# A change to a kernel

A Trainium2 kernel in Tile. Each change is traced through the code before it is run; then its result is given, and at the end why.

## The inputs

From the reference program:

~~~python
D_MODEL = 1024
BATCH = 1
SEQ = 512
DEPTH = 4
DEC_BATCH = 1
DEC_SEQ = 64
PAST_LEN = 512
CHUNK = 64
N_MIXERS = 3
N_HEADS = 16
N_KV_HEADS = 4
HEAD_DIM = 64
GQA_GROUP = N_HEADS // N_KV_HEADS
WINDOW = 128
WIN_CHUNKS = WINDOW // CHUNK
NUM_BUCKETS = 32
MAX_DISTANCE = 128
CONV_WIDTH = 31
MIX_BLOCK = 128
CMLP_GROUPS = 4
CMLP_DIM = 2 * D_MODEL
D_FF = 2816
FFN_CONV_WIDTH = 3
N_ATTN_LAYERS = (DEPTH + 2) // 3
N_CONV_LAYERS = (DEPTH + 1) // 3
N_CMLP_LAYERS = DEPTH // 3
RMS_EPS = 1e-6
LN_EPS = 1e-5
kernel_name = 'hybrid_chunk_causal_streaming_encoder_step'
~~~

The reference program's inputs, by name, type and shape:

~~~text
x_prompt: float32 [1, 512, 1024]
x_sample: float32 [1, 64, 1024]
cache_attn_k: float32 [2, 1, 128, 4, 64]
cache_attn_v: float32 [2, 1, 128, 4, 64]
state_conv: float32 [1, 1, 30, 1024]
state_ffn_conv: float32 [4, 1, 2, 5632]
rel_bias_table: float32 [32, 16]
norm_gain: float32 [4, 4, 1024]
attn_w_qkv: float32 [2, 1024, 1536]
attn_b_qkv: float32 [2, 1536]
attn_w_o: float32 [2, 1024, 1024]
attn_b_o: float32 [2, 1024]
attn_sinks: float32 [2, 16]
conv_w_pw1: float32 [1, 1024, 2048]
conv_b_pw1: float32 [1, 2048]
conv_w_dw: float32 [1, 31, 1024]
conv_b_dw: float32 [1, 1024]
conv_ln_g: float32 [1, 1024]
conv_ln_b: float32 [1, 1024]
conv_w_pw2: float32 [1, 1024, 1024]
conv_b_pw2: float32 [1, 1024]
cmlp_w_in: float32 [1, 1024, 4096]
cmlp_b_in: float32 [1, 4096]
cmlp_ln_g: float32 [1, 2048]
cmlp_ln_b: float32 [1, 2048]
cmlp_w_s: float32 [1, 4, 128, 128]
cmlp_b_s: float32 [1, 4, 128]
cmlp_w_out: float32 [1, 2048, 1024]
cmlp_b_out: float32 [1, 1024]
ffn_w_up: float32 [4, 1024, 5632]
ffn_w_dw: float32 [4, 3, 5632]
ffn_b_dw: float32 [4, 5632]
ffn_w_down: float32 [4, 2816, 1024]
~~~

## The kernel

This version passes the check below. Parts that the changes do not touch are left out, as marked.

~~~python
from contextlib import ExitStack
import concourse.bass as bass
import concourse.tile as tile
from concourse import mybir
from concourse.masks import make_identity
from concourse._compat import with_exitstack
F32 = mybir.dt.float32
F32R = mybir.dt.float32r
I32 = mybir.dt.int32
AF = mybir.ActivationFunctionType
ALU = mybir.AluOpType
AX = mybir.AxisListType
PSUM = bass.MemoryType.PSUM
DRAM = bass.MemoryType.DRAM
P = 128
D = 1024
KD = 8
NT = 576
HALF = ((0, 256), (256, 320))
FF = 2816
NF = 22
NEG = -1.0e30
APART = 1
CPACKS = (5, 4, 4, 4, 4, 4, 3, 3)
CORDER = (
    "R0 H2 R08 y0 R1 y1 R2 t1 H2 t0 i1 h2 g1 y2 r1 i0 l2 b1 C1 l2 g0 h2 d1 r0 d1 b0 x2 v0 l2 v1 l2 d0 x2 d03 C0 d0 x2 d04 "
    "x2 d0 t2 d1 i2 g2 d1 e1 H3 t2 e1 d1 i2 g2 e1 d1 b2 H3 d1 e0 d1 h3 d1 e0 d12 e0 d1 h3 e0 d12 e0 l32 e1 C2 j0 l3 x3 j1 "
    "l3 d2 x3 d24 x3 t3 H4 d2 i3 d22 x3 d2 H4 d22 h4 d2 e2 l42 e2 d2 H5 h4 d2 e2 l42 e2 g3 H5 y5 t3 r2 h5 x4 j2 v2 l5 i3 l5 "
    "g3 H6 h5 x4 y3 y7 b3 l52 C3 r3 t4 x4 v3 d3 i4 g4 d33 x4 h6 d34 x5 H6 t4 d3 i4 g4 x5 d3 b4 C4 d32 h6 d3 e3 t5 d3 e3 i5 "
# ... lines 30 to 36 stand in the diff
    "m002 n00 i01 l10 S01 e00 S01 l10 x02 e00 m01 e00 m01 e00 t02 m01 f00 i02 m01 h11 n01 r00 a00 S02 g00 a00 e01 t02 S02 "
    "g00 x03 e01 m022 i02 l11 e01 m02 h12 m02 T00 n02 t03 S03 e01 l11 S03 f01 x03 m03 i03 m03 P00 r01 e02 m03 g01 m03 e02 "
    "n03 g01 e02 l12 e03 l12 V00 e03 x10 a012 o002 t03 e03 w00 i03 w00 e03 T01 t10 x10 f03 P01 r03 a03 i10 g03 a03 e02 g03 "
    "f02 h13 r02 a02 g02 a02 T03 l13 g02 T01 P03 t10 S04 P01 T03 l13 S05 i10 V01 m04 m05 P03 m05 T02 o01 m04 o01 S05 n04 "
    "T02 P02 w01 S06 w01 e04 m05 S06 P02 m05 x11 n05 e04 m062 f04 e05 r04 B02 e05 m062 e05 g04 V02 n06 e05 t11 f05 a04 e06 "
    "V03 r05 a05 o02 g05 a05 o02 T04 e06 x11 g05 w022 o032 P04 w03 e06 w03 e06 f06 O00 r06 T05 a06 g06 T04 a06 S07 P05 t11 "
    "g06 S07 P04 m07 S08 i11 T06 m07 i11 V04 m08 P06 V05 m07 T06 m07 o04 o05 S08 n07 o05 m08 o04 x12 P06 w052 e07 m08 e07 "
    "m08 n08 e07 w042 e07 V06 z00 f07 t12 e08 S09 r07 x12 a07 o06 g07 o06 m09 i12 w06 g07 e08 w06 m09 e08 n09 a07 e08 z00 "
    "f08 T07 e09 t12 x13 e09 r08 a08 f09 g08 i12 a08 B03 r09 P07 a09 O01 g08 T07 t13 g09 S102 P07 z01 T08 i13 T09 m10 V07 "
# ... lines 46 to 56 left out
BORDER = {
    "xf": (
# ... lines 59 to 61 left out
        "P0 j0 P2 r0 P0 r0 Z0 j05 P3 j0 P2 j0 P3 r02 J0 r05 P3 v0 R0 x0 Z3 q0 v1 s0 v2 P1 h0 x1 Z2 v3 s1 P1 n0 h1 Z1 x2 n1 "
        "U3 h2 U0 e0 s2 U3 x3 U0 U2 n2 s3 U1 v4 h3 U0 x4 U1 n3 U2 s4 v5 U1 h4 U0 v6 U2 n4 g0 v7 x5 U2 x6 U0 s5 U2 x7 h5 U3 "
        "e1 s6 U1 s7 U3 n5 h6 g0 h7 n6 U3 n7 o0 U1 U3 O0 U1 k02 U0 k02 U1 k02 U0 k02 U1 k0 K0 U0 M0 U2 U3 f0 U2 U3 U2 f1"
    ),
    "vf": (
# ... lines 67 to 69 left out
        "x0 P2 v1 s0 P1 P2 x1 h0 Z2 v2 q0 x2 h1 P1 Z1 n0 s1 n1 s2 U1 h2 e0 U2 U1 n2 U2 v3 U0 x3 U1 U0 v4 s3 U2 v5 h3 g0 x4 "
        "n3 h4 U0 x5 U3 s4 U1 n4 h5 U0 v6 s5 U1 x6 U0 v7 h6 U2 x7 U3 s6 n5 U2 s7 U3 n6 h7 U1 e1 g0 n7 U1 o0 U2 U1 O0 U0 k02 "
        "U3 k02 U0 k02 U3 k02 U0 k0 K0 U3 M0 U2 U3 f0 U2 U3 f1"
    ),
    "fv": (
# ... lines 75 to 77 left out
        "j0 B0 j02 P0 j0 P2 j0 P3 j02 P2 j0 P3 j0 P2 r0 J0 r06 Z3 r02 v0 x0 R0 v1 s0 P0 x1 Z0 q0 v2 h0 Z1 x2 s1 n0 h1 Z2 v3 "
        "h2 n1 s2 U3 e0 U0 U3 U0 x3 U2 e1 U1 s3 U2 h3 U1 n2 g0 n3 U0 v4 U3 x4 U0 v5 U3 s4 x5 U2 h4 U1 v6 s5 U2 n4 h5 U1 x6 "
        "U3 n5 s6 U0 v7 h6 U2 x7 U0 U3 n6 h7 U2 s7 U0 n7 U3 U0 U3 U1 g0 U1 o0 U2 U1 O0 U2 U1"
    ),
    "fm": (
# ... lines 83 to 85 left out
        "P3 j0 P0 j0 Z0 r02 j03 P3 j0 P2 j0 P3 j0 P2 r02 J0 r05 Z2 v0 x0 R0 v1 s0 x1 P1 h0 P3 Z3 v2 q0 x2 s1 P1 n0 h1 Z1 v3 "
        "h2 n1 U0 s2 U4 e0 U0 U4 x3 U1 U3 e1 s3 U1 U3 h3 g0 n2 n3 U1 v4 U4 U1 x4 U0 v5 s4 U4 x5 U0 h4 U5 v6 h5 U2 n4 U5 s5 "
        "U2 n5 U4 v7 U0 U1 x6 U0 x7 s6 U2 U1 h6 U2 h7 U5 n6 U2 s7 n7 U5 U1 g0 U1 o0 U5 U0 O0 U0 k0 U5 k02 U2 k02 U5 k02 U2 "
        "k0 U3 k0 K0 U3 M0 U2 U3 f0 U5 U3 U4 U3 U4 U3 U4 f1"
    ),
    "fa": (
# ... lines 92 to 94 left out
        "P0 j0 Z2 j05 B0 j02 P0 j0 Z0 r05 J0 r04 R0 v0 x0 P3 q0 P1 v1 P3 h0 P1 x1 Z1 s0 n0 h1 P3 v2 Z3 s1 n1 e0 U3 U1 x2 U0 "
        "U1 e1 s2 U0 h2 U4 v3 U2 n2 U4 U2 x3 U1 v4 s3 U0 x4 h3 U4 g0 v5 h4 n3 s4 U2 n4 U3 U0 x5 U2 v6 h5 U0 x6 U2 s5 n5 U1 "
        "s6 U4 v7 h6 U0 x7 U1 n6 U4 s7 U1 h7 g0 n7 U1 o0 U0 U1 O0 U0 k02 U2 k0 U3 k02 U2 k02 U3 k02 U2 K0 U3 M0 U4 U3 f0 U4 "
# ... lines 98 to 131 left out
):
    nc = tc.nc
    V, S, G, T = nc.vector, nc.scalar, nc.gpsimd, nc.tensor
# ... lines 135 to 142 left out
    sp = pool("small", 2)
# ... lines 144 to 149 left out
    def mm_tile(name):
        return mmp.tile([P, 512], F32, tag="mm", name=name)
    def ms_tile(name):
        return msp.tile([P, 512], F32, tag="ms", name=name)
    def h_tile(name, dt=F32R):
        return hp.tile([P, NT], dt, tag="h", name=name)
    def b_tile(name, shape, dt=F32):
        return bp.tile(shape, dt, tag="b", name=name)
    def u_tile(name, shape, dt=F32):
        return up.tile(shape, dt, tag="ub", name=name)
# ... lines 160 to 163 left out
    ident = cp.tile([P, P], F32, tag="ident", name="ident")
    make_identity(nc, ident)
    ident4 = cp.tile([P, 32], F32, tag="ident4", name="ident4")
    by_four = ident.rearrange("p (m s) -> p m s", s=4)
    G.tensor_tensor(ident4, by_four[:, :, 0], by_four[:, :, 1], ALU.add)
    for q in (2, 3):
        G.tensor_tensor(ident4, ident4, by_four[:, :, q], ALU.add)
    ones = cp.tile([P, P], F32, tag="ones", name="ones")
    G.memset(ones, 1.0)
    thirty2 = cp.tile([P, 1], F32, tag="thirty2", name="thirty2")
    G.memset(thirty2, 1.0 / 32)
    def columns(name, pieces, n, tile_pool=None, tag="ct", bufs=2):
        pt = ms_tile(f"{name}_ps")
        ct = (tile_pool or sp).tile([P, n], F32, tag=tag, bufs=bufs, name=name)
        at, group, used, stage = 0, [], 0, None
# ... lines 179 to 189 left out
        for a in starts:
# ... lines 191 to 199 left out
            T.transpose(pt[:, a : a + m], stage[:m], ident[:m, :m])
        S.copy(ct, pt[:, :n])
# ... lines 202 to 205 left out
    def staged(name, load, shape):
# ... lines 207 to 210 left out
        names = " ".join("abc"[: len(shape)])
# ... lines 212 to 217 left out
    def split_weights(stage, eng=V):
# ... lines 219 to 221 left out
        for a in range(0, n, WCUT):
            e = min(n, a + WCUT)
            S.copy(hi[:, a:e], st[:, a:e])
# ... lines 225 to 240 left out
    def mm3(ps, items, start=0, stop=None):
        n = len(items)
        for i in range(start, n if stop is None else stop):
# ... lines 244 to 247 left out
    def bank(name, m=P, n=512):
        made = []
        def get():
            if not made:
                made.append(mm_tile(name)[:m, :n])
            return made[0]
        return get
    class Product:
        def __init__(self, bank, items, w=0):
# ... lines 257 to 268 left out
    def finish(parts):
        for part in parts:
            if part:
                for product in part[0]:
                    product.all()
                part[1]()
    def rsqrt_steps(name, ps, n, scale, eps):
        def narrow(tag, dt=F32):
            return sp.tile([P, 5], dt, tag=f"rq_{tag}", name=f"{name}_{tag}")[:, :n]
        v, b = narrow("v"), narrow("b", I32)
        y = b.bitcast(F32)
        t, u, z, w, o, s1, s2 = (narrow(tag) for tag in ("t", "u", "z", "w", "o", "s1", "s2"))
        return o, [
            lambda: V.tensor_scalar(v, ps, scale, eps, ALU.mult, ALU.add),
            lambda: V.tensor_scalar(b, v.bitcast(I32), -0.5, 1597463007.0, ALU.mult, ALU.add),
            lambda: V.tensor_tensor(t, y, y, ALU.mult),
            lambda: V.scalar_tensor_tensor(u, t, -0.5 * 0.375, v, ALU.mult, ALU.mult),
            lambda: V.scalar_tensor_tensor(z, u, 1.5 * 0.375, y, ALU.add, ALU.mult),
            lambda: V.tensor_tensor(s1, z, z, ALU.mult),
            lambda: V.scalar_tensor_tensor(s2, s1, 1.0 / 0.375**2, v, ALU.mult, ALU.mult),
            lambda: V.scalar_tensor_tensor(w, s2, 10.0 / 3.0, s2, ALU.subtract, ALU.mult),
            lambda: V.scalar_tensor_tensor(o, w, 5.0, z, ALU.add, ALU.mult),
# ... lines 291 to 296 left out
    class RowSums:
        def __init__(self, name, hf, ps=None):
            self.ps, self.hf, self.first = ms_tile(f"{name}_c") if ps is None else ps, hf, True
        def add(self, parts, last, weight=None):
            columns = [(0, P, 0, 0), (0, P, 1, P)] + [(0, 64, 2, 256), (64, 64, 2, 192)] * self.hf
            ops = [(t, c) for t in parts for c in columns]
            for q, (t, (o, m, j, a)) in enumerate(ops):
                T.matmul(self.ps[o : o + m, j : j + 1], t[:, a : a + m], (ones if weight is None else weight)[:, :1], start=self.first, stop=(last and q >= len(ops) - 1 - self.hf))
                self.first = False
        def all(self, parts):
            self.add(parts, True)
            return self.ps[:, : 2 + self.hf]
    def spread(name, r, hf, ps=None, upper=False):
        ps = ms_tile(f"{name}_b") if ps is None else ps
        for j in range(2):
            T.matmul(ps[:, j * P : (j + 1) * P], r[:, j : j + 1].to_broadcast([P, P]), ident, start=True, stop=True)
        if hf == 1:
            a = 64 * upper
            T.matmul(ps[:, 256:320], r[a : a + 64, 2:3].to_broadcast([64, P]), ident[a : a + 64, a : a + 64], start=True, stop=True)
        return ps[:, : HALF[hf][1]]
    def half(t, hf):
        a, n = HALF[hf]
        return t[:, a : a + n]
    class Squares:
        def __init__(self, name, acc, hf, apart, new=w_tile):
            self.name, self.acc, self.hf, self.apart, self.new = name, half(acc, hf), hf, apart, new
            self.n, self.parts, self.rows = 0, [self.acc], None
        def add(self, src, eng=None):
            def square(q):
                if eng:
                    eng.tensor_tensor(q, src, src, ALU.mult)
                else:
                    S.activation(q, src, AF.Square)
            if self.n == 0:
                square(self.acc)
            else:
                q = self.new(f"{self.name}_sq{self.n}", [P, 320])[:, : HALF[self.hf][1]]
                square(q)
                if self.n < KD - self.apart:
                    G.tensor_tensor(self.acc, self.acc, q, ALU.add)
                else:
                    self.parts.append(q)
            self.n += 1
        def begin(self):
            self.rows = RowSums(self.name, self.hf)
            self.rows.add(self.parts[:-1], False)
            self.parts = self.parts[-1:]
        def sums(self):
# ... lines 345 to 349 left out
    class BankSums:
        def __init__(self, name, acc, hf, new, tag=ms_tile):
            self.name, self.acc, self.hf, self.new, self.tag = name, half(acc, hf), hf, new, tag
            self.n, self.parts, self.ps = 0, [], None
        def add(self, src):
            q = self.new(f"{self.name}_sq{self.n + len(self.parts)}", [P, 320])[:, : HALF[self.hf][1]]
            S.activation(q, src, AF.Square)
            self.parts.append(q)
        def flush(self):
            if self.ps is None:
                self.ps = self.tag(f"{self.name}_c")
            for q in self.parts:
                g = 32 * (self.n % 4)
                T.matmul(self.ps[g : g + 32, : HALF[self.hf][1]], ones[:, :32], q, start=(self.n < 4), stop=(self.n >= 4))
                self.n += 1
            self.parts = []
        def copy(self):
            S.copy(self.acc, self.ps[:, : HALF[self.hf][1]])
        def sums(self):
            rows = RowSums(self.name, self.hf, self.ps)
            rows.add([self.acc], True, thirty2)
            return self.ps[:, : 2 + self.hf]
    x = [xp.tile([P, NT], F32, tag=f"x{t}", name=f"x{t}") for t in range(KD)]
    class Norm:
        def __init__(self, i, s):
# ... lines 375 to 377 left out
            self.hi = [h_tile(f"{n}_hi{t}") for t in range(KD)]
            self.lo = [h_tile(f"{n}_lo{t}") for t in range(KD)]
            self.acc = cp.tile([P, NT], F32, tag="accx", name=f"{n}_acc")
            self.R = cp.tile([P, NT], F32, tag="R", name=f"{n}_R")
            self.r, self.sq = [None, None], [None, None]
        def high(self, t, hf):
            S.activation(half(self.hi[t], hf), half(x[t], hf), AF.Copy, scale=gain(self.i, self.s, t))
        def low(self, t, hf):
            V.scalar_tensor_tensor(half(self.lo[t], hf), half(x[t], hf), gain(self.i, self.s, t), half(self.hi[t], hf).bitcast(F32), ALU.mult, ALU.subtract)
        def square(self, t, hf, eng=None):
            if self.sq[hf] is None:
                if (self.i, self.s) == (layers[0], 0):
                    self.sq[hf] = Squares(f"{self.name}_{hf}", self.acc, hf, 0)
                else:
                    self.sq[hf] = BankSums(f"{self.name}_{hf}", self.acc, hf, w_tile, ms_tile if hf else mm_tile)
            self.sq[hf].add(half(x[t], hf), *(eng,) * (eng is not None))
        def rms_steps(self, hf):
            self.r[hf], steps = rsqrt_steps(f"{self.name}_{hf}", self.sq[hf].sums(), 2 + hf, 1.0 / D, 1e-6)
            return steps
        keep = False
        def spread(self, hf):
            S.copy(half(self.R, hf), spread(f"{self.name}_{hf}", self.r[hf], hf, self.sq[hf].ps))
# ... lines 400 to 403 left out
        def pair(self, k, hf):
            return half(self.hi[k], hf), half(self.lo[k], hf)
        def products(self, w, hf):
            return [((w[0][:, k], w[1][:, k]), self.pair(k, hf)) for k in range(KD)]
        def tokens(self, k, a, n):
            return self.hi[k][:, a : a + n], self.lo[k][:, a : a + n]
    class Output:
        def __init__(self, i, s, bias=None):
            self.i, self.s, self.bias = i, s, bias
            self.name = f"o{i}_{s}"
            self.y = [h_tile(f"{self.name}_y{m}", F32) for m in range(KD)]
            acc = cp.tile([P, NT], F32, tag="accy", name=f"{self.name}_acc")
            self.final = (i, s) == (layers[-1], 3)
            self.sq = [Squares(f"{self.name}_0", acc, 0, APART, u_tile), Squares(f"{self.name}_1", acc, 1, OPART, u_tile) if self.final else BankSums(f"{self.name}_1", acc, 1, u_tile)]
            self.r, self.left = [None, None], []
        def psum(self, m, hf):
            return mm_tile(f"{self.name}_p{m}_{hf}")[:, : HALF[hf][1]]
        def evacuate(self, m, hf, ps, first, last, square=True):
            ys = half(self.y[m], hf)
            if not first:
                V.tensor_tensor(ys, ps, ys, ALU.add)
            elif self.bias is not None:
                S.activation(ys, ps, AF.Identity, bias=self.bias[:, m : m + 1])
            else:
                S.copy(ys, ps)
            if last and square:
                self.sq[hf].add(ys)
                if self.final:
                    S.activation(ys, ys, AF.Copy, scale=gain(self.i, self.s, m))
        def scale_steps(self, hf):
            self.r[hf], steps = rsqrt_steps(f"{self.name}_{hf}", self.sq[hf].sums(), 2 + hf, 1.0 / D, 1e-6)
            return steps
        def block(self, name, wchunk, per, kt, first, last, tail=4, m0=0):
            for m0 in range(m0, KD, per):
# ... lines 438 to 442 left out
                for hf in range(2):
                    for m in range(m0, m0 + per):
                        if hf and last and m0 >= KD - tail:
                            self.left.append((m, items(m, hf)))
                            continue
# ... lines 448 to 462 left out
    def between(out, n, begun):
        kind = "f" if out.s == 3 else "v" if out.i % 3 == 1 else "x"
# ... lines 465 to 467 left out
        at = {}
        def part(hf, j):
            made = parts[hf]
            while sum(len(p[0]) for p in made) <= j:
                made.append(next(begun[len(made)]))
            return [q for p in made for q in p[0]][j]
        def times(*key):
            k = at[key] = at.get(key, -1) + 1
# ... lines 476 to 481 left out
        def do(kind, t):
            hf = int(kind.islower())
            ys, xs = half(out.y[t], hf), half(x[t], hf)
            if kind == "L":
                evacuations[t] = late[t]()
            elif kind == "E":
                evacuations[t](square=False)
            elif kind == "Q":
                out.sq[1].add(half(out.y[out.left[t][0]], 1))
            elif kind == "G":
                out.sq[1].flush()
            elif kind == "F":
                out.sq[1].copy()
            elif kind in "DI":
                chains["cj"["DI".index(kind)]] = out.scale_steps("DI".index(kind))
            elif kind in "BO":
                chains["rk"["BO".index(kind)]] = n.rms_steps("BO".index(kind))
            elif kind in "cjrk":
                chains[kind].pop(0)()
            elif kind in "dJ":
                hf = "dJ".index(kind)
                rb[hf] = spread(f"{out.name}_{hf}", out.r[hf], hf, out.sq[hf].ps)
            elif kind == "w":
                load(t)
            elif kind == "l":
                lows[t].pop(0)()
            elif kind in "Vv":
                V.tensor_tensor(ys, rb[hf], ys, ALU.mult)
            elif kind in "Xx":
                V.scalar_tensor_tensor(xs, ys, gain(out.i, out.s, t), xs, ALU.mult, ALU.add)
            elif kind in "Hh":
                n.high(t, hf)
            elif kind in "Ss":
                n.square(t, hf)
            elif kind in "Nn":
                n.low(t, hf)
            elif kind in "Ag":
                n.sq[hf].flush()
            elif kind in "ao":
                n.sq["ao".index(kind)].copy()
            elif kind in "RK":
                hf = "RK".index(kind)
                rb[n, hf] = spread(f"{n.name}_{hf}", n.r[hf], hf, n.sq[hf].ps)
            elif kind in "qM":
                hf = "qM".index(kind)
                S.copy(half(n.R, hf), rb[n, hf])
            elif kind == "P":
                part(0, t).early(times("P", t))
            elif kind == "Z":
                part(0, t).late()
            elif kind == "U":
                part(1, t).step(times("U", t))
# ... lines 534 to 541 left out
    def after(out):
        xo = {}
        def turned(name, src, b, c):
            n = 128 if b < 4 else 64
            pt = mm_tile(name)
            for t in range(4):
                T.transpose(pt[:n, t * P : (t + 1) * P], src[c * 4 + t][:, b * P : b * P + n], ident)
            return pt[:n]
        def turn(b, c):
            xo[b, c] = b_tile(f"xo{b}_{c}", [P, 512])[: 128 if b < 4 else 64]
            S.copy(xo[b, c], turned(f"xo{b}_{c}_p", x, b, c))
        def store(b, c, pt):
# ... lines 554 to 557 left out
            if b == 4:
                q = b_tile(f"yo{b}_{c}", [P, 512])[:n]
                S.activation(q, pt, AF.Copy, scale=r)
                G.tensor_tensor(o, q, o, ALU.add)
            else:
                V.scalar_tensor_tensor(o, pt, r, o, ALU.mult, ALU.add)
# ... lines 564 to 604 left out
    def turn_x(pieces, blocks):
        for b in blocks:
            n = 128 if b < 4 else 64
            for c in range(2):
                pt = mm_tile(f"xt{b}_{c}")
                for t in range(4):
                    T.transpose(pt[:, t * P : t * P + n], pieces[b, c][:n, t * P : (t + 1) * P], ident[:n, :n])
                for t in range(4):
                    (V.tensor_copy if t % 2 else S.copy)(x[c * 4 + t][:, b * P : b * P + n], pt[:, t * P : t * P + n])
    FBLK = ((0, 2), (2, 4), (6, 4), (10, 4), (14, 4), (18, 4))
    def ffn(i):
# ... lines 616 to 619 left out
        fo = sp.tile([P, 2, 2, 44], F32, tag="fo", bufs=1, name=f"f{i}_fo")
# ... lines 621 to 623 left out
        def pair(p):
            n = f"f{i}_{p}"
            ws = []
            for q in range(2):
                ws.append(wload(f"{n}_w{q}", w_up, 0, KD, q * FF + p * P, P, lo_eng(p)))
# ... lines 629 to 636 left out
            for hf in range(2):
                ps = [bank(f"{n}_p{hf}{q}", n=HALF[hf][1]) for q in range(2)]
                def evacuate(hf=hf, ps=ps):
                    if hf == 0:
                        begin()
                    for q in range(2):
                        b = 2 + hf * 256
                        V.tensor_tensor(ub[q][:, b : b + 256], ps[q]()[:, :256], h.R[:, hf * 256 : hf * 256 + 256], ALU.mult)
                        if hf == 1:
                            V.tensor_tensor(ub[q][:, 516:580], ps[q]()[:, 256:320], h.R[:, 512:576], ALU.mult)
                yield [Product(ps[q], h.products(ws[q], hf)) for q in range(2)], evacuate
            cv = [None, None]
            for q in range(2):
# ... lines 650 to 654 left out
                V.scalar_tensor_tensor(y, ub[q][:, 1:579], ct[:, 1, c : c + 1], y, ALU.mult, ALU.add)
                V.scalar_tensor_tensor(y, ub[q][:, 0:578], ct[:, 0, c : c + 1], y, ALU.mult, ALU.add)
                cv[q] = y
            S.activation(cv[0], cv[0], AF.Gelu_apprx_tanh)
            am = w_tile(f"{n}_a", [P, NT])
            V.tensor_tensor(am[:, 0:512], cv[0][:, 0:512], cv[1][:, 0:512], ALU.mult)
            V.tensor_tensor(am[:, 512:576], cv[0][:, 514:578], cv[1][:, 514:578], ALU.mult)
            a_hi[p] = b_tile(f"{n}_ah", [P, NT], F32R)
            a_lo[p] = b_tile(f"{n}_al", [P, NT], F32R)
            S.copy(a_hi[p], am)
            V.tensor_tensor(a_lo[p], am, a_hi[p].bitcast(F32), ALU.subtract)
        def block(b):
            k0, nk = FBLK[b]
            last = b == len(FBLK) - 1
            def wchunk(m0):
                return wload(f"f{i}_d{b}_{m0}", w_down, k0, nk, m0 * P, 256)
            def kt(k, hf):
                return half(a_hi[k0 + k], hf), half(a_lo[k0 + k], hf)
# ... lines 673 to 689 left out
        for s, dst in ((0, p_ffn_conv), (1, s_ffn_conv)):
            pt = ms_tile(f"f{i}_fo{s}")
            T.transpose(pt[:88, :P], fo[:, s].rearrange("p t c -> p (t c)"), ident)
            rows = sp.tile([88, P], F32, tag="forow", bufs=1, name=f"f{i}_fr{s}")
            S.copy(rows, pt[:88, :P])
            nc.sync.dma_start(dst[i, 0].rearrange("w (c p) -> (w c) p", p=P), rows)
    rel = []
    def relative_bias():
# ... lines 698 to 701 left out
        oh = b_tile("onehot_sb", [32, LT])
        nc.sync.dma_start(oh, onehot)
        pb = ms_tile("bias_ps")
        T.matmul(pb[:16, :LT], table, oh, start=True, stop=True)
        bsb = b_tile("bias_sb", [16, LT])
# ... lines 707 to 713 left out
    def attention(i, j, late=False):
# ... lines 715 to 719 left out
        ct = sp.tile([P, 18], F32, tag="ct", name=f"{n}_ct")
        vb = sp.tile([P, 256], F32, tag="mix", name=f"{n}_vb")
        sink = sp.tile([P, 2, 16], F32, tag="sink", name=f"{n}_sink")
        nsink = sp.tile([P, 2, 16], F32, tag="nsink", name=f"{n}_nsink")
        vt = [b_tile(f"{n}_v{c}", [P, 2, 256]) for c in range(3)]
        ks = b_tile(f"{n}_ks", [P, 2, 192])
        def constants():
# ... lines 727 to 731 left out
            pt = ms_tile(f"{n}_ctp")
            T.transpose(pt[:, :18], rows, ident[:18, :18])
            S.copy(ct, pt[:, :18])
# ... lines 735 to 743 left out
            ck = b_tile(f"{n}_ck", [P, 256])
            nc.sync.dma_start(ck, cache_attn_k[j, 0].rearrange("w h d -> w (h d)"))
            nc.sync.dma_start(vt[2][:, 1], cache_attn_v[j, 0].rearrange("w h d -> w (h d)"))
            ptc = ms_tile(f"{n}_ckp")
            for p in range(2):
                T.transpose(ptc[:, p * P : (p + 1) * P], ck[:, p * P : (p + 1) * P], ident)
            S.copy(ks[:, :, 0:128], ptc[:, :256].rearrange("p (a b) -> p a b", a=2))
# ... lines 751 to 753 left out
        def project(name, w, hf, bias, prompt, sample):
            ps = bank(name, n=HALF[hf][1])
            def evacuate():
                for dst, a, e in ((prompt, 0, 256), (sample, 256, 320))[: 1 + hf]:
                    V.tensor_tensor(dst, ps()[:, a:e], h.R[:, hf * 256 + a : hf * 256 + e], ALU.mult)
                    S.activation(dst, dst, AF.Identity, bias=bias)
            return Product(ps, h.products(w, hf)), evacuate
        kt = [b_tile(f"{n}_k{p}", [P, 512]) for p in range(2)]
# ... lines 762 to 764 left out
        def value(b):
            m = 128 if b < 4 else 64
            ps = bank(f"{n}_vp{b}", m, 256)
            def evacuate():
                r = h.r[b // 2] if b < 4 else h.r[1]
                c = b % 2 if b < 4 else 2
                V.scalar_tensor_tensor(vtok(b), ps(), r[:m, c : c + 1], vb[:m], ALU.mult, ALU.add)
            return Product(ps, [(h.tokens(k, b * P, m), (wv[k // 4][0][:, k % 4], wv[k // 4][1][:, k % 4])) for k in range(KD)], 1), evacuate
# ... lines 773 to 776 left out
        def keys():
            for p in range(2):
                wk.append(wload(f"{n}_wk{p}", w_qkv, 0, KD, 1024 + p * P, P, V if late else lo_eng(0)))
# ... lines 780 to 793 left out
        pk = ms_tile(f"{n}_kop")
        for p in range(2):
            T.transpose(pk[:, p * P : (p + 1) * P], kt[p][:, 384:512], ident)
            T.transpose(pk[:64, 256 + p * P : 256 + (p + 1) * P], ks[:, p, 128:192], ident)
        S.copy(ko[:, 0], pk[:, :256])
        S.copy(ko[:64, 1], pk[:64, 256:512])
# ... lines 800 to 805 left out
        qt, qs = {}, b_tile(f"{n}_qs", [P, 2, 4, 64])
# ... lines 807 to 812 left out
        def query_weights(p, g):
            def load(st):
                for s in range(2):
                    c = p * 512 + s * 256 + g * 64
                    nc.sync.dma_start(st[:, :, s * 64 : s * 64 + 64], rows_cols(w_qkv, 0, KD, c, 64))
            split((p, g), f"{n}_wq{p}{g}", load, [KD, P])
        def query(p, g):
            hf = len(turns.setdefault((p, g), []))
            ps = mm_tile(f"{n}_qp{p}{g}{hf}")[:, : HALF[hf][1]]
# ... lines 822 to 828 left out
        def query_turn(p, g):
            hf = turned[p, g]
            turned[p, g] += 1
            if hf == 0:
                qt[p, g] = b_tile(f"{n}_q{p}{g}", [P, 512])
            for dst, a, e in parts_of(p, g, hf):
                V.tensor_tensor(dst, turns[p, g][hf][:, a:e], h.R[:, hf * 256 + a : hf * 256 + e], ALU.mult)
# ... lines 836 to 843 left out
        def load_bias(group):
            p, c = divmod(group, 2)
            bt = [b_tile(f"{n}_bt{group}{s}", [P, 2, 256]) for s in range(2)]
# ... lines 847 to 849 left out
            bs = b_tile(f"{n}_bs{group}", [P, 2, 192])
# ... lines 851 to 860 left out
        class Unit:
# ... lines 862 to 870 left out
            def next(self, kind):
                k = self.at.get(kind, 0)
# ... lines 873 to 876 left out
            def narrow(self, tag):
                return sp.tile([P, 4], F32, tag=tag, bufs=3, name=f"{self.name}_{tag}")[:, : self.nh]
# ... lines 879 to 884 left out
            def scores(self):
# ... lines 886 to 891 left out
                for s in range(2):
                    ro = slice(64 * s, 64 * s + 64)
                    ps = mm_tile(f"{self.name}_sp{k}{s}")[:, :nk]
# ... lines 895 to 901 left out
            def maxima(self):
                j, ps, bias = self.left.pop(0)
                V.tensor_tensor_reduce(out=self.sc(j), in0=ps, in1=bias, scale=0.125, scalar=NEG, op0=ALU.add, op1=ALU.max, accum_out=self.mx[:, j : j + 1])
            def shift(self):
                self.nm, self.es = self.narrow("nm"), self.narrow("es")
                V.scalar_tensor_tensor(self.by_s(self.nm), self.by_s(self.mx), -1.0, self.of_sink(nsink), ALU.mult, ALU.min)
                V.tensor_tensor(self.by_s(self.es), self.of_sink(sink), self.by_s(self.nm), ALU.add)
# ... lines 909 to 915 left out
            def reciprocals(self):
                self.ri = self.narrow("ri")
                V.tensor_tensor(self.es, self.es, self.den, ALU.add)
# ... lines 919 to 925 left out
            def turn(self):
# ... lines 927 to 930 left out
                pp = ms_tile(f"{self.name}_tp{k}")
                for j in range(nh):
                    T.transpose(pp[:kn, j * P : (j + 1) * P], self.sc(j)[:, k * P : k * P + kn], ident)
                self.turned.append((pp, kn))
            def keep(self):
# ... lines 936 to 938 left out
                S.copy(pT[:kn, : nh * P], pp[:kn, : nh * P])
                self.pT.append((pT, kn))
            def values(self):
                p, b, w = self.p, self.b, self.nh // 2 * P
                self.po = mm_tile(f"{self.name}_o")
# ... lines 944 to 951 left out
            def columns(self, kind):
                q = self.next(kind)
                w = 64 if self.smp else P
                return (self.p, 2 * self.c + q), self.po[:, q * w : (q + 1) * w], slice(self.b * P, self.b * P + w)
            def high(self):
# ... lines 957 to 959 left out
                S.copy(o_hi[o][:, at], src)
# ... lines 961 to 971 left out
        def output_tile(p):
            return lambda k, hf: (half(o_hi[p, k], hf), half(o_lo[p, k], hf))
# ... lines 974 to 981 left out
        def output_sum(m):
            hf = summed.get(m, 0)
            summed[m] = hf + 1
            V.tensor_scalar(half(out.y[m], hf), first_half[m][hf], out.bias[:, m : m + 1], None, ALU.add)
# ... lines 986 to 990 left out
        def do(kind, at):
# ... lines 992 to 997 left out
            elif kind == "B":
                load_bias(at)
            elif kind == "O":
                split(("o", at), *output_load(0, 2 * at))
            elif kind == "z":
                lows["o", at].pop(0)()
            elif kind == "Y":
                output_product(at)
            elif kind == "y":
# ... lines 1007 to 1024 left out
    def conv_module(i, j):
        n = f"v{i}"
        rows = lambda a, k: (a[j].rearrange("(c p) -> c p", p=P), k)
        packs, at = [], 296
# ... lines 1029 to 1037 left out
        V.tensor_copy(pm.rearrange("p (r s) -> p r s", s=4), ident.rearrange("p (s r) -> p r s", s=4))
        pps = ms_tile(f"{n}_tp_ps")
        T.matmul(pps[:, : at - 296], pm, ct[:, 296:at], start=True, stop=True)
        tp = sp.tile([P, at - 296], F32, tag="tp", bufs=1, name=f"{n}_tp")
        S.copy(tp, pps[:, : at - 296])
        stt = columns(f"{n}_st", [(state_conv[j, 0].rearrange("w (c p) -> (w c) p", p=P), 240)], 240, tag="mix").rearrange("p (w c) -> p w c", c=8)
        gl, po = {}, []
        halves, place = {}, {}
        ngain = sp.tile([P, 8], F32, tag="ngain", bufs=1, name=f"{n}_ngain")
        V.tensor_scalar(ngain, ct[:, 24:32], -1.0, None, ALU.mult)
        ds = {}
        yield
        def weights_in(c, q, eng):
            return wload(f"{n}_{c}_w{q}", conv_w_pw1[j], 0, KD, q * D + c * P, P, eng)
        def begin_gated(c):
            g = gl[c] = b_tile(f"{n}_{c}_glu", [P, 636])
            G.memset(g[:, 0:30], 0.0)
            G.tensor_copy(g[:, 542:572], stt[:, :, c])
        class Gated:
            def __init__(self, c, hf, ws):
                self.c, self.hf, self.m = c, hf, f"{n}_{c}"
                self.ps = [bank(f"{self.m}_p{hf}{q}", n=HALF[hf][1]) for q in range(2)]
                self.products = [Product(self.ps[q], h.products(ws[q], hf)) for q in range(2)]
            def turn(self):
                self.t = []
                for q in range(2):
                    self.t.append(up.tile([P, 320], F32, tag="ub", name=f"{self.m}_t{self.hf}{q}")[:, : HALF[self.hf][1]])
                    V.tensor_tensor(self.t[q], self.ps[q](), half(h.R, self.hf), ALU.mult)
            def sigmoid(self):
                S.activation(self.t[1], self.t[1], AF.Sigmoid, bias=ct[:, 8 + self.c : 9 + self.c])
            def gate(self):
                c, g = self.c, gl[self.c]
                for to, a, e in ((30, 0, 256), (572, 256, 320))[: 1 + self.hf]:
                    to += 256 * self.hf * (a == 0)
                    V.scalar_tensor_tensor(g[:, to : to + e - a], self.t[0][:, a:e], ct[:, c : c + 1], self.t[1][:, a:e], ALU.add, ALU.mult)
# ... lines 1073 to 1076 left out
        def pointwise(c):
# ... lines 1078 to 1082 left out
            for hf in range(2):
                half_ = Gated(c, hf, ws)
                if hf:
                    halves[c] = [None, half_]
                    place.update({(kind, c): 1 for kind in "tig"})
                yield half_.products, half_.all
        cuts = ((0, 256), (256, NB))
        class Tile:
# ... lines 1091 to 1099 left out
            def copies(self):
                w = NB + self.te - 4
                self.cp = [b_tile(f"{self.m}_g{q}", [P, w]) for q in range(4)]
# ... lines 1103 to 1116 left out
            def vector(self):
                k, w, g = self.tap("d")
                if k == self.te:
                    self.cv = b_tile(f"{self.m}_cv", [P, NB])
                    S.activation(self.cv, g, AF.Identity, bias=ct[:, 16 + self.c : 17 + self.c], scale=w)
                else:
                    V.scalar_tensor_tensor(self.cv, g, w, self.cv, ALU.mult, ALU.add)
            def tensor(self):
                k = self.k["e"]
                self.k["e"] += 1
                if k == 0:
                    self.pc = [mm_tile(f"{self.m}_pc{z}") for z in range(2)]
                for z, (a, e) in enumerate(cuts):
                    for q in range(4):
                        T.matmul(
                            self.pc[z][32 * q : 32 * q + 32, : e - a], self.dg[q][:, k], self.cp[q][:, a + 4 * k : e + 4 * k],
                            start=(k == 0), stop=(self.c < 4 and k == self.packs - 1),
                        )
            def tensor_end(self):
                pc = self.pc
# ... lines 1137 to 1146 stand in the diff
                c, g = self.c, self.g
                if c % 2 == 0:
                    po.append(sp.tile([30, 2, 256], F32, tag="mix", name=f"{n}_po{c}"))
                self.pt = pt = ms_tile(f"{self.m}_ro")
                T.transpose(pt[:30, 0:P], g[:, 512:542], ident)
                T.transpose(pt[:30, P : 2 * P], g[:, 606:636], ident)
            def rows(self):
                c, pt = self.c, self.pt
                S.copy(po[c // 2][:, :, (c % 2) * P : (c % 2 + 1) * P], pt[:30, : 2 * P].rearrange("p (a b) -> p a b", a=2))
# ... lines 1156 to 1175 stand in the diff
                for at, d in enumerate(ds.values()):
                    T.matmul(ps[hf], ones, half(d, hf), start=(at == 0), stop=(at == len(ds) - 1))
            yield
            for hf in range(2):
                S.mul(half(about, hf), ps[hf], -1.0 / (len(ds) * P))
            yield
            for d in ds.values():
                V.tensor_tensor(d, d, about, ALU.add)
            yield
        squared = set()
# ... lines 1186 to 1192 left out
        about = b_tile(f"{n}_about", [P, NT])
        sums = []
        tiles, ws, out_ws, lows, steps = {}, {}, {}, {}, []
        def tile_of(c):
            if c not in tiles:
                tiles[c] = Tile(c)
            return tiles[c]
        stages = []
        def load(*args):
            name, w, k0, nk, c0, ncol = args
            stages.append(staged(name, lambda st: nc.sync.dma_start(st, rows_cols(w, k0, nk, c0, ncol)), [nk, ncol]))
        def split(key, weights):
            n0 = len(pending)
            weights.append(split_weights(stages.pop(0), None))
            lows.setdefault(key, []).extend(pending[n0:])
# ... lines 1208 to 1216 stand in the diff
                    steps.append(spread(f"{h.name}_1", h.r[1], 1))
                else:
                    S.copy(half(h.R, 1), steps.pop())
            elif kind in "mnu":
                if kind == "m":
                    steps.append(centre())
                next(steps[0])
            elif kind == "H":
                q = asked[c] = asked.get(c, -1) + 1
                load(f"{n}_{c}_w{q}", conv_w_pw1[j], 0, KD, q * D + c * P, P)
            elif kind == "h":
                split(c, ws.setdefault(c, []))
            elif kind == "l":
                lows[c].pop(0)(V)
            elif kind == "W":
                load(f"{n}_w2{c}", conv_w_pw2[j], 0, KD, c * P, P)
            elif kind == "O":
                split(("o", c), out_ws.setdefault(c, []))
            elif kind == "o":
                lows["o", c].pop(0)(V)
            elif kind == "x":
                hs = halves.setdefault(c, [])
                if not hs:
                    begin_gated(c)
                if not hs or not hs[-1].products:
                    hs.append(Gated(c, len(hs), ws[c]))
                hs[-1].products.pop(0).all()
            elif kind in "tig":
# ... lines 1245 to 1250 stand in the diff
                    "b": t.vector, "C": t.copies, "d": t.vector, "e": t.tensor, "y": t.diagonals, "w": t.tensor_end,
                    "j": t.join, "r": t.state, "v": t.rows, "z": t.square, "q": t.squares,
                }[kind]()
        with tc.manual_schedule(engines=CONV_ENGINES):
            for step in CORDER.split():
                count, step = (int(step[2:]) if step[2:] else 1), step[:2]
                for _ in range(count):
                    do(step[0], int(step[1]))
        out = Output(i, 1, ct[:, 40:48])
        c_hi = [h_tile(f"{n}_chi{c}") for c in range(KD)]
        c_lo = [h_tile(f"{n}_clo{c}") for c in range(KD)]
        def wchunk(m0):
            if m0 in out_ws:
                return out_ws[m0][0]
            return wload(f"{n}_w2{m0}", conv_w_pw2[j], 0, KD, m0 * P, P)
        def kt(k, hf):
            return half(c_hi[k], hf), half(c_lo[k], hf)
# ... lines 1268 to 1282 stand in the diff
                chains.append([
                    lambda dm=dm, s1=s1: V.tensor_scalar(dm, s1, 1.0 / D, None, ALU.mult),
                    lambda dm=dm, s1=s1, d2=d2: V.tensor_tensor(d2, dm, s1, ALU.mult),
                    lambda vr=vr, s2=s2, d2=d2: V.tensor_tensor(vr, s2, d2, ALU.subtract),
                    *steps_,
                    lambda dm=dm, r=r, t=dr[hf]: V.tensor_tensor(t, dm, r, ALU.mult),
                ])
            run_all(chains[0])
            def spread_both(hf):
                ps = [ms_tile(f"{n}_rd{hf}")] if hf == 0 else [mm_tile(f"{n}_rd{hf}{q}") for q in range(2)]
                for q, to in enumerate((rb, dr)):
                    at = 256 * q * (hf == 0)
                    db[hf, q] = spread("", to[hf], hf, ps[-q * hf][:, at : at + HALF[hf][1]], True)
            spread_both(0)
            work = []
            def centred(c, hf):
                t = w_tile(f"{n}_n{c}{hf}", [P, 320])[:, : HALF[hf][1]]
                V.tensor_tensor(t, db[hf, 0], half(ds[c], hf), ALU.mult)
# ... lines 1301 to 1303 left out
                S.activation(t, t, AF.Silu, bias=ct[:, 32 + c : 33 + c], scale=ngain[:, c : c + 1])
                S.copy(half(c_hi[c], hf), t)
# ... lines 1306 to 1309 left out
            def low():
                t, c, hf = work.pop(0)
                V.tensor_tensor(half(c_lo[c], hf), t, half(c_hi[c], hf).bitcast(F32), ALU.subtract)
            def products(ms, hf, k):
                for m in ms:
# ... lines 1315 to 1317 left out
                    mm3(po[m, hf], [((wh[:, q], wl[:, q]), kt(q, hf)) for q in range(KD)], k, k + 1)
# ... lines 1319 to 1322 left out
            todo = [(c, hf) for hf in range(2) for c in range(KD)]
            for q in range(2 * KD + LNLAG):
# ... lines 1325 to 1332 left out
                if 0 <= q < KD:
                    products(range(4), 0, q)
                elif q >= KD:
                    products(range(OUTER), 1, q - KD)
                if q == KD - 1 + EV:
                    evacuate(range(4), 0)
            evacuate(range(OUTER), 1)
            for m in range(OUTER, 4):
                for k in range(KD):
                    products([m], 1, k)
                evacuate([m], 1)
        out.sq[1].flush()
# ... lines 1345 to 1347 left out
    def chunk_mlp(i, j):
# ... lines 1349 to 1351 left out
        wsT = sp.tile([P, 4, P], F32, tag="mix", name=f"{n}_wsT")
        wss = w_tile(f"{n}_wss", [P, 4, P])
        nc.sync.dma_start(wss, cmlp_w_s[j].rearrange("g i j -> i g j"))
        pt = ms_tile(f"{n}_wsp")
        for g in range(4):
            T.transpose(pt[:, g * P : (g + 1) * P], wss[:, g], ident)
        S.copy(wsT, pt.rearrange("p (g i) -> p g i", g=4))
        G.memset(wsT[64:128, :, 0:64], 0.0)
        bsb = sp.tile([P, 4, P], F32, tag="mix", name=f"{n}_bsb")
        nc.sync.dma_start(bsb, dram(cmlp_b_s[j], 0, [[0, P], [128, 4], [1, 128]]))
        wsum = sp.tile([P, 4, P], F32, tag="mix2", bufs=1, name=f"{n}_wsum")
        pt = ms_tile(f"{n}_wsump")
        T.matmul(pt, ones, wsT.rearrange("p g i -> p (g i)"), start=True, stop=True)
        S.copy(wsum, pt.rearrange("p (g i) -> p g i", g=4))
        yield
        v = {}
        stats = sp.tile([P, 5, 4, 6], F32, tag="bn", bufs=1, name=f"{n}_bn")
        for c in range(4):
            for b in range(5):
                v[b, c] = b_tile(f"{n}_v{b}{c}", [P, 512])
        def v_cols(c):
# ... lines 1373 to 1378 left out
            for hf, blocks in enumerate(((0, 1), (2, 3, 4))):
                ps, products = {}, []
                for b in blocks:
                    m = 128 if b < 4 else 64
                    ps[b] = bank(f"{n}_vp{c}{b}", m, 256)
                    products.append(Product(ps[b], [(h.tokens(k, b * P, m), (wv[k // 4][0][:, k % 4], wv[k // 4][1][:, k % 4])) for k in range(KD)], 1))
                def evacuate(hf=hf, blocks=blocks, ps=ps):
                    for b in blocks:
# ... lines 1387 to 1389 left out
                        V.scalar_tensor_tensor(vs, ps[b](), h.r[hf][:m, rc : rc + 1], bias[:m], ALU.mult, ALU.add)
# ... lines 1391 to 1399 left out
        mv = sp.tile([P, 5, 2], F32, tag="mv", bufs=1, name=f"{n}_mv")
# ... lines 1401 to 1405 left out
        nm = sp.tile([P, 5], F32, tag="nm5", bufs=1, name=f"{n}_nm")
# ... lines 1407 to 1415 left out
        for c in range(4):
# ... lines 1417 to 1420 left out
            G.tensor_tensor(vo, vo, bb, ALU.add)
# ... lines 1422 to 1425 left out
        def u_tile(c):
            m = f"{n}_u{c}"
            w = wload(f"{m}_w", w_in, 0, KD, c * P, P)
            us[c] = u = up.tile([P, NT], F32, tag="ub", name=m)
            for hf in range(2):
                ps = mm_tile(f"{m}_p{hf}")[:, : HALF[hf][1]]
                mm3(ps, [((w[0][:, k], w[1][:, k]), h.pair(k, hf)) for k in range(KD)])
                V.tensor_tensor(half(u, hf), ps, half(h.R, hf), ALU.mult)
            S.activation(u, u, AF.Gelu_apprx_tanh, bias=ct[:, c : c + 1])
        def gate_tile(c):
            m, g, u = f"{n}_u{c}", c // 4, us[c]
            gate = up.tile([P, NT], F32, tag="ub", name=f"{m}_g")
            shift = sp.tile([P, P], F32, tag="shift", name=f"{m}_t")
            V.scalar_tensor_tensor(shift, wsum[:, g], ct[:, 40 + c : 41 + c], bsb[:, g], ALU.mult, ALU.add)
            gain_ = ct[:, 24 + c : 25 + c]
            cc = slice((c % 4) * P, (c % 4 + 1) * P)
            for hf in range(2):
                pg = mm_tile(f"{m}_g{hf}")
# ... lines 1444 to 1448 left out
                V.scalar_tensor_tensor(
                    blocks(gate[:, hf * 256 : hf * 256 + 256]), blocks(pg[:, :256]), gain_, shift[:, None, :].to_broadcast([P, 2, P]), ALU.mult, ALU.add
                )
                if hf:
                    V.scalar_tensor_tensor(gate[:, 512:576], pg[:, 256:320], gain_, shift[:, 0:64], ALU.mult, ALU.add)
            G.tensor_tensor(u, u, gate, ALU.mult)
            a_tile = (lambda name: w_tile(name, [P, NT], F32R)) if c < 8 else (lambda name: b_tile(name, [P, NT], F32R))
            a_hi[c], a_lo[c] = a_tile(f"{m}_ah"), a_tile(f"{m}_al")
            S.copy(a_hi[c], u)
            V.tensor_tensor(a_lo[c], u, a_hi[c].bitcast(F32), ALU.subtract)
        MBLK = ((0, 2), (2, 2), (4, 2), (6, 2), (8, 4), (12, 4))
        def block(b):
# ... lines 1461 to 1465 left out
            def kt(k, hf):
                return half(a_hi[k0 + k], hf), half(a_lo[k0 + k], hf)
            out.block(f"{n}_o{b}", wchunk, per, kt, b == 0, last, tail=8)
        b = 0
        for c in range(16 + MLAG):
            if c < 16:
                u_tile(c)
# ... lines 1473 to 1483 left out
    def first(h, begun, constants):
# ... lines 1485 to 1492 left out
        for t in range(KD):
# ... lines 1494 to 1498 left out
        for t in range(KD):
            h.square(t, 0, G)
# ... lines 1501 to 1510 left out
        for t in range(KD):
            h.high(t, 1)
            h.low(t, 1)
            h.square(t, 1)
# ... lines 1515 to 1517 left out
    for at, i in enumerate(layers):
# ... lines 1519 to 1568 left out
~~~

## The check

Each version is built for the chip and then run in the instruction-level simulator with its race detector on. The run must end, and the outputs must be finite and agree with the reference within bounds. A version can fail by a data race, a semaphore race, a deadlock, NaN or inf, wrong values, a read of memory that it has not written, or a refusal by the build. The simulator fills memory that was never written with NaN and refuses most reads of bytes that still belong to an earlier tile. Tile gives a tile its slot at its first write; tiles of one tag take their slots in the order in which the code first writes them, while other ready work may be reordered; a deadlock over slots is found when the kernel is built. The race detector takes semaphore waits and drains, with what follows from them, as order. Queue order serves between TensorE's matmuls and transposes, except in the row-tile case below; on another engine it does not order a compute instruction's write after an earlier compute instruction's read, whatever the distance. It also counts as data races, when nothing orders them, two engines on one PSUM bank and 32-partition quadrant, reads included; two matmuls from different row tiles of one tiling mode into one bank and quadrant; and two Pool instructions in which different Q7 cores both read or both write the same 16 partitions, the cores being counted from each operand's start partition. A wait on an engine's compute instruction covers its earlier compute instructions. Most reads of SBUF or PSUM bytes last written under another tensor's name are refused, padding included.

## Change 1, to the kernel above

~~~diff
--- before.py
+++ after.py
@@ -30,7 +30,7 @@
     "g5 y4 e3 l62 e3 l62 r4 H7 j3 x5 v4 d43 H7 d4 m0 d4 h7 d4 l72 d4 W0 x5 n1 d42 u0 x6 h7 l7 z1 l7 z3 t5 W1 q1 d4 q3 z0 i5 "
     "d4 q0 z2 g5 x6 d4 b5 C5 d4 d5 r5 t6 q2 v5 d5 i6 x6 g6 d54 x6 O0 d54 e4 O1 t6 e4 d5 i6 g6 e5 d52 e5 d5 o0 e5 o0 o1 W2 "
     "e5 o1 d4 w5 b6 y6 d6 e4 W3 j5 e4 d6 z5 d6 w4 d6 C6 d6 x7 j4 d6 z4 d6 x7 d63 x7 d6 t7 d6 i7 g7 d6 x7 O2 d64 e6 O3 t7 d6 "
-    "i7 e6 g7 o2 b7 e6 o2 d7 q4 C7 d7 w6 d7 r7 d7 r6 d7 q5 v6 j6 v7 d7 z6 d7 q6 d76 e7 d72 e7 d7 e7 d72 w7 o32 j7 z7 q7 K0"
+    "i7 e6 g7 o2 b7 e6 o2 d7 q4 C7 d7 w6 d7 r7 d7 r6 d7 q5 v6 j6 v7 d7 z6 d7 q6 d76 e7 d72 e7 d7 e7 d72 w7 o32 j72 z72 q72"
 )
 AORDER = (
     "h00 l002 x00 h01 x00 t00 l01 i00 l01 B00 B01 x01 t00 h02 i00 l022 x01 t01 i01 h03 l03 S00 l03 S00 x02 m002 t01 h10 "
@@ -1137,10 +1137,13 @@
                 T.matmul(pc[0][:, :256], ident, about[:, :256], start=False, stop=True)
                 T.matmul(pc[1][:, :256], ident, about[:, 256:512], start=False, stop=False)
                 T.matmul(pc[1][:, 286:350], ident, about[:, 512:], start=False, stop=True)
-            def join(self):
-                d = b_tile(f"{self.m}_d", [P, NT])
-                ds[self.c] = d
+            def join(self, hf=None):
+                if hf != 1:
+                    ds[self.c] = b_tile(f"{self.m}_d", [P, NT])
+                d = ds[self.c]
                 for z, b, a, e in ((0, 0, 0, 256), (1, 0, 256, 512), (1, 286, 542, NB)):
+                    if hf not in (None, z):
+                        continue
                     t0 = a - 30 * (a == 542)
                     V.tensor_tensor(d[:, t0 : t0 + e - a], self.pc[z][:, b : b + e - a], self.cv[:, a:e], ALU.add)
             def state(self):
@@ -1156,20 +1159,25 @@
                 if c % 2:
                     for s, dst in ((0, p_conv), (1, s_conv)):
                         nc.sync.dma_start(dst[j, 0][:, (c // 2) * 256 : (c // 2 + 1) * 256], po[c // 2][:, s])
-            def square(self):
-                self.sq = u_tile(f"{self.m}_sq", [P, NT])
-                S.activation(self.sq, ds[self.c], AF.Square)
-            def squares(self):
+            def square(self, hf=None):
+                if hf != 1:
+                    self.sq = u_tile(f"{self.m}_sq", [P, NT])
+                part = (lambda t: t) if hf is None else (lambda t: half(t, hf))
+                S.activation(part(self.sq), part(ds[self.c]), AF.Square)
+            def squares(self, hf=None):
                 if not squared:
                     sums.append(mm_tile(f"{n}_sums"))
                 for z, (a, e) in enumerate(((0, 256), (256, NT))):
+                    if hf not in (None, z):
+                        continue
                     for at, t in enumerate((ds[self.c], self.sq)):
                         g = 64 * z + 32 * at
                         T.matmul(
                             sums[0][g : g + 32, : e - a], ones[:, :32], t[:, a:e],
                             start=(not squared), stop=(len(squared) == KD - 1),
                         )
-                squared.add(self.c)
+                if hf != 0:
+                    squared.add(self.c)
         def centre():
             ps = [mm_tile(f"{n}_f{hf}")[:, : HALF[hf][1]] for hf in range(2)]
             for hf in range(2):
@@ -1208,9 +1216,7 @@
             del pending[n0:]
         asked = {}
         def do(kind, c):
-            if kind == "K":
-                S.activation(sp.tile([P, 1], F32, tag="mu", name=f"{n}_silu"), ones[:, :1], AF.Silu)
-            elif kind == "R":
+            if kind == "R":
                 if c == 0:
                     r_steps.pop(0)()
                 elif c == 1:
@@ -1245,6 +1251,10 @@
                 at = place.get((kind, c), 0)
                 place[kind, c] = at + 1
                 {"t": Gated.turn, "i": Gated.sigmoid, "g": Gated.gate}[kind](halves[c][at])
+            elif kind in "jzq" and c == KD - 1:
+                at = place.get((kind, c), 0)
+                place[kind, c] = at + 1
+                {"j": Tile.join, "z": Tile.square, "q": Tile.squares}[kind](tile_of(c), at)
             else:
                 t = tile_of(c)
                 {
@@ -1268,15 +1278,18 @@
         with tc.manual_schedule(engines={*ENGINES, mybir.EngineType.Activation}):
             rb, db, chains, dr = {}, {}, [], {}
             both = b_tile(f"{n}_both", [P, 320])
+            both_t = [ms_tile(f"{n}_both_t"), mm_tile(f"{n}_both_t1")]
             for hf in range(2):
-                S.copy(both[64 * hf : 64 * hf + 64, : HALF[hf][1]], sums[0][64 * hf : 64 * hf + 64, : HALF[hf][1]])
-            ps = ms_tile(f"{n}_both_t")
-            for q in range(2):
-                T.transpose(ps[:, q * P : (q + 1) * P], both[:, q * P : (q + 1) * P], ident)
-            T.transpose(ps[:, 320:384], both[64:128, 192:320], ident[64:128, 64:128])
+                ps = both_t[hf]
+                b = slice(64 * hf, 64 * hf + 64)
+                S.copy(both[b, : HALF[hf][1]], sums[0][b, : HALF[hf][1]])
+                for q in range(2 + hf):
+                    a = q * P if q < 2 else 192
+                    T.transpose(ps[:, q * P + 64 * hf : q * P + 64 * hf + 64], both[b, a : a + P], ident[b, b])
+            S.activation(sp.tile([P, 1], F32, tag="mu", name=f"{n}_silu"), ones[:, :1], AF.Silu)
             for hf in range(2):
                 nb = 2 + hf
-                s1, s2 = (ps[:, : nb * P].rearrange("p (b c) -> p b c", c=P)[:, :, at + 64 * hf] for at in (0, 32))
+                s1, s2 = (both_t[hf][:, : nb * P].rearrange("p (b c) -> p b c", c=P)[:, :, at + 64 * hf] for at in (0, 32))
                 dm, d2, vr, dr[hf] = (sp.tile([P, 3], F32, tag=tag, name=f"{n}_{tag}{hf}")[:, :nb] for tag in ("dm", "d2", "vr", "dr"))
                 r, steps_ = rsqrt_steps(f"{n}_s{hf}", vr, nb, 1.0 / D, 1e-5)
                 rb[hf] = r
~~~

### Trace

1. The diff, hunk by hunk.
- Hunk 1: `CORDER` ends in `j72 z72 q72` in place of `j7 z7 q7 K0`.
- Hunk 2: `join(hf)` makes `ds[c]` (tag `b`) unless `hf == 1` and skips pieces of the other half; it reads `pc[0]`, `pc[1]`, `cv`.
- Hunk 3: `square(hf)` (tag `ub`) and `squares(hf)` work per half; `squared.add` is skipped for `hf == 0`; PSUM tile `sums[0]`.
- Hunk 4: kind `K` (the Silu warm-up, tag `mu`) leaves `do`.
- Hunk 5: kinds `j`, `z`, `q` with `c == 7` take a counter from `place` as `hf`.
- Hunk 6: `both_t` becomes two PSUM tiles (tags `ms` and `mm`); the transposes are per half with 64-row inputs; the Silu warm-up follows them; `s1`, `s2` read `both_t[hf]`.

2. Parsing. `count, step = (int(step[2:]) if step[2:] else 1), step[:2]` turns `j72` into two calls of `do("j", 7)`. Do the counters start at 0? The only printed presetting is `place.update({(kind, c): 1 for kind in "tig"})`, which has no `j`, `z` or `q` key. So `at` is 0, then 1. Can another kind enter the new branch? The test is `kind in "jzq"` with a single letter, and the earlier branches take `R`, `mnu`, `H`, `h`, `l`, `W`, `O`, `o`, `x`, `tig`. In the printed lines of the order, `j7`, `z7` and `q7` stand only at the end. `tile_of(7)` returns the cached tile.

3. `join` for tile 7. With `hf = 0`: the tile is made, and only z = 0 runs: `d[:, 0:256] = pc[0][:, 0:256] + cv[:, 0:256]`. With `hf = 1`: no new tile; piece (1, 0, 256, 512) writes `d[:, 256:512]`; piece (1, 286, 542, NB) has `t0 = 512` and reads `pc[1]` from column 286. `tensor_end` writes `pc[1][:, 286:350]`, 64 wide, so NB = 606 and `d[:, 512:576]` is written. All 576 columns get the same three VectorE instructions in the same order as before. Tiles 0 to 6 pass `hf=None`, and `hf not in (None, z)` is false for them.

4. `square` for tile 7. `hf = 0` writes `sq[:, 0:256]` from `d[:, 0:256]`; `hf = 1` writes `half(t, 1)`, columns 256:576. `HALF[1] = (256, 320)` matches the cut `(256, NT)` of `squares`. One `ub` tile is made, as before, and both reads follow both `join` calls in the trace.

5. `squares`, the flags. The calls come as q1, q3, q0, q2, q4, q5, q6, q7, q7. At q1 `squared` is empty: `sums` gets its tile and four matmuls at g = 0, 32, 64, 96 carry `start=True`, each in its own quadrant. At q4, a middle trip, `len(squared)` is 4: no start, no stop. Before q7 the set holds seven entries. First call, `hf = 0`: g = 0 and 32, width 256, `stop=True`, and the set stays at seven by `if hf != 0`. Second call: g = 64 and 96, width 320, `stop` again true, then the add. `not squared` is false both times, so no second `sums` tile and no clearing of bits. The matmul sequence equals the old one.

6. The warm-up. Removed and re-added with the same operands: reads `ones[:, :1]`, writes a fresh `mu` tile that nothing reads. No wait of another instruction went with it. Its ScalarE neighbours are now the copy into `both[64:128]` and later work on other tiles. It sits inside a `manual_schedule` that includes the Activation engine, and depends only on a constant and an `mu` slot.

7. `both`, who writes what. `hf = 0`: `both[0:64, 0:256]`; `hf = 1`: `both[64:128, 0:320]`. Transposes for `hf = 0`: q = 0 reads `both[0:64, 0:128]` into `ps[:, 0:64]`, q = 1 reads columns 128:256 into `ps[:, 128:192]`. For `hf = 1`: columns 0:128 into `ps[:, 64:128]`, 128:256 into `ps[:, 192:256]`, and `a = 192`, columns 192:320, into `ps[:, 320:384]`. Every read lies in what the copy of that half wrote. Shapes: input [64, 128], identity `ident[b, b]` [64, 64] starting at the input's partition, output [128, 64] from partition 0, fp32 into PSUM.

8. What `s1`, `s2` read. `hf = 0`: view of columns 0:256, index 0 and 32, so columns 0, 128 and 32, 160, inside 0:64 and 128:192. `hf = 1`: view of 0:384, index 64 and 96, so columns 64, 192, 320 and 96, 224, 352, inside the three written ranges. Do the values keep their meaning? The old full transpose put row p of `both` in column `q * P + p`; the new one puts row `64 * hf + r` in column `q * P + 64 * hf + r`. Same place, same number. The third block is the old `ps[:, 320:384]` transpose moved to `both_t[1]`.

9. Row tiles. The `hf = 0` transposes take rows 0:64 and the `hf = 1` ones rows 64:128: two row tiles of one mode, all four quadrants written. The Trainium skill, PSUM — Partial Sum Buffer, warns that such writes into one bank and quadrant collide. Is it one bank? `both_t = [ms_tile(...), mm_tile(...)]` gives two tiles of different pools, both live, so two banks. Within each tile all writes come from one row tile, where matmuls complete in program order.

10. Engines on the `sums[0]` bank. The copy of partitions 0:64 may now start while TensorE writes g = 64 and 96. Those are quadrants 0, 1 against 2, 3, which the check does not count; each copy reads what its own quadrants' matmuls wrote, a tracked dependency. VectorE chain 0 reads the `ms` bank while TensorE writes the `mm` bank of `both_t[1]`: separate banks.

11. Slots of tag `mm`. `both_t1` is one more tile. It is first written after `sums[0]` is copied for `hf = 1`, the last printed read of `sums[0]`; the `pc` tiles of tile 7 are released by `join`. So it can take a freed slot. It stays live until chain 1's third step, `tensor_tensor(vr, s2, d2)`. Then `spread_both(1)` takes two `mm` tiles, while `products(range(4), 0, q)` hold accumulators `po[m, 0]` until `q == KD - 1 + EV`. Could four accumulators plus `both_t1` plus two spreads exceed the pool? The spreads read `rb[1]` and `dr[1]`, which follow the last read of `both_t1`, so its slot is free before they need one, and the peak at that point is unchanged. Before it, the load is `both_t1` plus the accumulators, one tile where two follow. The pool's `bufs`, the tag of `po` and the place where chain 1 runs are left out. On tag `ms`, `both_t[0]` is now released after chain 0, earlier than before.

12. Weighing. No fault was traced: coverage, flags and indices hold in steps 3 to 8. The riskiest new access is the pair of 64-row transposes from different row tiles, closed by the line that makes `both_t` two tiles. A slot cycle on `mm` remains possible only through unprinted lines. The forecast is a pass.

Verdict before the run: it passes the check (chance of passing: 85 in 100).

### Result

The version passed the check. It also gave the right result on a Trainium2 chip.

## Why change 1 passed

A near version failed with a data race:

~~~text
PsumBankConflict: PSUM bank conflict (core 0): PE WRITE(v1_both_t_9953) and the earlier PE WRITE(v1_both_t_9953) both use PSUM bank 6, partitions 0-31, and nothing orders them: the earlier instruction is PE instruction #5678 and engine PE is only synchronized with PE instructions through #5676. PSUM collision: two Tensor Engine matmuls from different row tiles (stationary operands at SBUF partitions 0 and 64, tiling mode 64x128) write the same PSUM bank quadrant (partitions 0-127 and 0-127) without ordering. The PE array runs different row tiles of one tiling mode concurrently; on trn2 this is NRT error 1004 (PSUM_COLLISION) at 4 or more fp32 columns per matmul and silently wrong sums at 1-2 [cut]
~~~

From that version to this one:

~~~diff
--- before.py
+++ after.py
@@ -1279,6 +1279,7 @@
             rb, db, chains, dr = {}, {}, [], {}
             both = b_tile(f"{n}_both", [P, 320])
-            ps = ms_tile(f"{n}_both_t")
+            both_t = [ms_tile(f"{n}_both_t"), mm_tile(f"{n}_both_t1")]
             for hf in range(2):
+                ps = both_t[hf]
                 b = slice(64 * hf, 64 * hf + 64)
                 S.copy(both[b, : HALF[hf][1]], sums[0][b, : HALF[hf][1]])
@@ -1289,5 +1290,5 @@
             for hf in range(2):
                 nb = 2 + hf
-                s1, s2 = (ps[:, : nb * P].rearrange("p (b c) -> p b c", c=P)[:, :, at + 64 * hf] for at in (0, 32))
+                s1, s2 = (both_t[hf][:, : nb * P].rearrange("p (b c) -> p b c", c=P)[:, :, at + 64 * hf] for at in (0, 32))
                 dm, d2, vr, dr[hf] = (sp.tile([P, 3], F32, tag=tag, name=f"{n}_{tag}{hf}")[:, :nb] for tag in ("dm", "d2", "vr", "dr"))
                 r, steps_ = rsqrt_steps(f"{n}_s{hf}", vr, nb, 1.0 / D, 1e-5)
~~~

The riskiest place is the set of transposes out of `both`. The passing kernel ran two full-height transposes with `ident` and only one from `both[64:128, 192:320]`, so a single 64-row tile wrote the bank. The change makes every transpose 64 rows high: `both[b, a : a + P]` with `b` at partitions 0:64 for `hf = 0` and 64:128 for `hf = 1`. These are two row tiles of one tiling mode, and each output spans partitions 0 to 127.

The rule is in the Trainium skill, PSUM — Partial Sum Buffer: TensorE writes from different row tiles into one bank and quadrant collide, and software must keep them apart. The message states the same rule.

The near version kept one tile, `ps = ms_tile(f"{n}_both_t")`, for both halves. Its message names two PE writes to `v1_both_t_9953` in bank 6, stationary operands at partitions 0 and 64, mode 64x128, unordered; disjoint columns did not help. It gives only #5678 for the earlier write; the pair is likely the last `hf = 0` transpose and the first `hf = 1` one.

The line `both_t = [ms_tile(f"{n}_both_t"), mm_tile(f"{n}_both_t1")]` with `ps = both_t[hf]` gives each row tile its own PSUM tile, and `s1`, `s2` read `both_t[hf]` at unchanged columns. The chip run confirms the values.

The trace in hindsight. Step 9 decided it: it identified the two row tiles and closed the collision with the two-tile line, the one the near version lacks. One sentence of step 10 does not hold: Tile serializes two engines on one bank within a tensor, so the copy of partitions 0:64 of `sums[0]` does not overlap the matmuls at g = 64 and 96. The step's conclusion, no collision on that bank, stands. Step 11 rested on left-out lines (the pool's `bufs`, the tag of `po`, where chain 1 runs); the successful build settles that no slot cycle on `mm` arises. Step 2 read from `CORDER`, which the kernel and the diff together print whole, the single use of `j7`, `z7`, `q7`, and step 3 inferred NB = 606 from `pc[1][:, 286:350]`; the right result bears both out.

To carry over. When a full-height TensorE transpose or matmul is split into pieces whose inputs start at different partitions (0 and 64 here), check that the pieces of different row tiles do not write the same PSUM bank and quadrant unordered. Disjoint columns of one tile are not enough; a PSUM tile per row tile is.
